# A change to a kernel

A Trainium2 kernel in raw Bass. Each change is traced through the code before it is run; then its result is given, and at the end why.

## The inputs

From the reference program:

~~~python
D_MODEL = 1024
BATCH = 1
SEQ = 2048
DEPTH = 1
DEC_BATCH = 8
DEC_SEQ = 1
PAST_LEN = 16384
PAGE_SIZE = 128
N_HEADS = 8
N_KV_HEADS = 2
HEAD_DIM = 64
Q_GROUP = N_HEADS // N_KV_HEADS
ATTN_DIM = N_HEADS * HEAD_DIM
KV_DIM = N_KV_HEADS * HEAD_DIM
WINDOW = 128
ATTN_BLOCK = WINDOW
ROPE_THETA = 10000.0
ATTN_SCALE = HEAD_DIM ** -0.5
CONV_CH = D_MODEL - ATTN_DIM
CONV_WIDTH = 31
MIX_DIM = ATTN_DIM + CONV_CH
IN_DIM = ATTN_DIM + 2 * KV_DIM + 2 * CONV_CH
N_GROUPS = 4
EXPERTS_PER_GROUP = 8
N_EXPERTS = N_GROUPS * EXPERTS_PER_GROUP
TOP_K_IN_GROUP = 2
D_FF_EXPERT = 256
DISPATCH_BLOCK = 128
LN_EPS = 1e-5
NEG_INF = -1e30
ALPHA = (2.0 * DEPTH) ** 0.25
BETA = (8.0 * DEPTH) ** -0.25
kernel_name = "hymba_swa_sink_conformer_hiermoe_step"
_drawn_inputs = setup_inputs
def setup_inputs(seed: int = 0) -> dict:
    key = jax.random.key(seed)
    ks = jax.random.split(key, 24)
    def nrm(k, shape, scale):
        return jax.random.normal(k, shape, jnp.float32) * scale
    col_scale = jnp.ones((IN_DIM,), jnp.float32).at[ATTN_DIM + KV_DIM:ATTN_DIM + 2 * KV_DIM].set(BETA)
    return {
        "x_prompt": nrm(ks[0], (BATCH, SEQ, D_MODEL), 1.0),
        "x_sample": nrm(ks[1], (DEC_BATCH, DEC_SEQ, D_MODEL), 1.0),
        "cache_k": nrm(ks[2], (DEPTH, DEC_BATCH, WINDOW, N_KV_HEADS, HEAD_DIM), 1.0),
        "cache_v": nrm(ks[3], (DEPTH, DEC_BATCH, WINDOW, N_KV_HEADS, HEAD_DIM), 0.5),
        "state_conv": nrm(ks[4], (DEPTH, DEC_BATCH, CONV_WIDTH - 1, CONV_CH), 0.5),
        "w_in": nrm(ks[5], (DEPTH, D_MODEL, IN_DIM), D_MODEL ** -0.5) * col_scale,
        "b_in": nrm(ks[6], (DEPTH, IN_DIM), 0.02),
        "sinks": nrm(ks[7], (DEPTH, N_HEADS), 1.0),
        "conv_w": nrm(ks[8], (DEPTH, CONV_WIDTH, CONV_CH), CONV_WIDTH ** -0.5),
        "conv_b": nrm(ks[9], (DEPTH, CONV_CH), 0.02),
        "ln_conv_g": 1.0 + nrm(ks[10], (DEPTH, CONV_CH), 0.05),
        "ln_conv_b": nrm(ks[11], (DEPTH, CONV_CH), 0.02),
        "w_out": nrm(ks[12], (DEPTH, MIX_DIM, D_MODEL), MIX_DIM ** -0.5) * BETA,
        "b_out": nrm(ks[13], (DEPTH, D_MODEL), 0.02),
        "ln1_g": 1.0 + nrm(ks[14], (DEPTH, D_MODEL), 0.05),
        "ln1_b": nrm(ks[15], (DEPTH, D_MODEL), 0.02),
        "w_router_group": nrm(ks[16], (DEPTH, D_MODEL, N_GROUPS), D_MODEL ** -0.5),
        "w_router_expert": nrm(ks[17], (DEPTH, D_MODEL, N_GROUPS, EXPERTS_PER_GROUP), D_MODEL ** -0.5),
        "w1": nrm(ks[18], (DEPTH, N_EXPERTS, D_MODEL, D_FF_EXPERT), D_MODEL ** -0.5),
        "w3": nrm(ks[19], (DEPTH, N_EXPERTS, D_MODEL, D_FF_EXPERT), D_MODEL ** -0.5),
        "w2": nrm(ks[20], (DEPTH, N_EXPERTS, D_FF_EXPERT, D_MODEL), D_FF_EXPERT ** -0.5) * BETA,
        "ln2_g": 1.0 + nrm(ks[21], (DEPTH, D_MODEL), 0.05),
        "ln2_b": nrm(ks[22], (DEPTH, D_MODEL), 0.02),
    }
def setup_inputs(seed=0):
    import zlib
    import numpy as np
    out = dict(_drawn_inputs(seed))
    spreads = {}
    factors = {'sinks': 59.807,
     'conv_b': 4.322,
     'ln_conv_g': 3.164,
     'ln_conv_b': 7.161,
     'ln2_b': 2.834,
     'b_out': 3.217}
    for name, (base, spread) in spreads.items():
        noise = np.random.default_rng([zlib.crc32(name.encode()), seed]).standard_normal(out[name].shape)
        drawn = base * np.exp(spread * noise) if base else spread * noise
        out[name] = __import__('jax').numpy.asarray(drawn.astype(out[name].dtype))
    for name, factor in factors.items():
        out[name] = (out[name] * factor).astype(out[name].dtype)
    return out
~~~

## The kernel

This version passes the check below. Parts that the changes do not touch are left out, as marked.

~~~python
from contextlib import ExitStack
import numpy as np
import concourse.bass as bass
from concourse import mybir
F32 = mybir.dt.float32
I32 = mybir.dt.int32
U32 = mybir.dt.uint32
ALU = mybir.AluOpType
ACT = mybir.ActivationFunctionType
AX = mybir.AxisListType.X
P = 128
D = 1024
SEQ = 2048
DEC = 8
HEADS, KVH, HD = 8, 2, 64
G = HEADS // KVH
HALF = HD // 2
AD = HEADS * HD
# ... lines 19 to 23 left out
NG, EPG = 4, 8
NE = NG * EPG
# ... lines 26 to 29 left out
NEG = -1e30
PAST = 16384
QKV = AD + 2 * KVD
KD = D // P
# ... lines 34 to 36 left out
PAIRS = 2 * TOK
U = P // 2
NU = (PAIRS + NE * U - 2) // U
NB = -(-NU // 2)
RING = 3
WR = 4
WCOLS = 2 * KD * FF + 2 * D
WINS = SEQ // 32
SPAN = 32 + TAPS - 1
CHUNKS = 16
MAXC = -(-TOK // P)
NBT = 2 * NB
assert NBT <= P
UN = 6
CAP = MAXC * P
# ... lines 52 to 87 left out
def laid_out(inputs):
# ... lines 89 to 102 left out
    attn = w_out[0:AD].reshape(KVH, G, HD, D).transpose(0, 2, 1, 3).reshape(P, G, D)
# ... lines 104 to 107 left out
    toe = np.zeros((CHUNKS, P, 8, 2, 2, 32), np.float32)
    channel = np.arange(CH).reshape(2, 2, CHUNKS, 8)
# ... lines 110 to 113 left out
    got["toe"] = toe.reshape(CHUNKS, P, 1024)
# ... lines 115 to 120 left out
    got["slots"] = empty_slots()
    got["zeros"] = np.zeros((P, D), np.float32)
    return {f"in_{name}": np.ascontiguousarray(value, dtype=np.float32) for name, value in got.items()}
def after(eng, sem, tile, per=1):
    if isinstance(tile, int) and tile < 0:
        return
    eng.wait_ge(sem, (tile + 1) * per)
SEMS = """const_in params_in wc_in0 wc_in1 wc_in2 wqkv_in w_out_in xt_in0 xt_in1 g_init ln1_in pad_in
pe_x c_ev sig_ok u_ok u_st ug_in toe_in0 toe_in1
pe_q q_ev kv_ev rope_q rope_k pe_T T_ev pe_scA pe_scB scA_ev scB_ev nmA_ok nmB_ok expA_ok expB_ok pA_ok pB_ok
pe_fA pe_fB ptA_ev ptB_ev pe_vB at_ev at_st pe_cv cv_ev cvd_st0 cvd_st1
cn_in0 cn_in1 am_in0 am_in1 xr_in0 xr_in1 bx_ok xb_ok cstat_ok cnm_ok z_ev pe_z zl_ok zs_ok mix_ok
pe_o0 pe_o1 o0_ev o1_ev lstat_ok lrs_ok dg_ok lz_ok h_ok h_out0 h_out1 pe_hT hT_ev pe_ro ro_ev ro_nm ro_e1 ro_d ro_e2
oh_ok pe_rk rk_ev slot_ok sc_out0 sc_out1 last_out s_cache s_kc s_row s_vs s_state
pe_sA sA_ev pe_sB pe_sC sm_ok s_exp s_p pe_sD sD_ev pe_sF s_fin sconv_ok pe_sN sN_ev
slots_in dummy_out tab_build pe_tab eids_ok idx_ok tab_in0 tab_in1 tab_in2
wu0_ok wu1_ok wd_ok pe_mid xg_in0 xg_in1 xg_in2 w0_ld w1_ld w2_ld y_out pe_xg pe_up pe_gT pe_dn xgT_ev a_sig g_ok gT_ev y_ev0 y_ev1
ln2_in c_in0 c_in1 c_in2 c_in3 c_in4 c_ve c_rs c_dg c_z c_y c_out
""".split()
def layer(nc, a, o, scratch):
    with ExitStack() as ctx:
        s = {n: ctx.enter_context(nc.semaphore(n)) for n in SEMS}
        def sb(name, cols, dt=F32, rows=P):
            return ctx.enter_context(nc.sbuf_tensor(name, [rows, cols], dt))
# ... lines 145 to 147 left out
        h_dram, acc_dram, slots_dram, u_dram, conv_dram, at_dram = scratch
# ... lines 149 to 161 left out
        C = {n: const[:, x:y] for n, (x, y) in _c.items()}
        ident = C["ident"]
# ... lines 164 to 178 left out
        def take(cols):
            at = used[0]
# ... lines 181 to 189 left out
        smA = view(take(G * 2 * P), i=G, s=2 * P)
        smB = view(take(G * 2 * P), i=G, s=2 * P)
        ptA = view(take(G * 2 * P), i=G, w=2, t=P)
        ptB = view(take(G * 2 * P), i=G, w=2, t=P)
        V = [take(KVD) for _ in range(3)]
        qT = view(take(AD), g=G, t=P)
# ... lines 196 to 222 left out
        NROW = DEC * (TAPS - 1) // 2
        mx, nm, rs, es, dd, li = (sm[:, 8 * i:8 * i + 8] for i in range(6))
# ... lines 225 to 238 left out
        bank_T = ctx.enter_context(nc.psum_tensor("bank_T", [P, 1024], F32))
        bank_S = ctx.enter_context(nc.psum_tensor("bank_S", [P, 1024], F32))
# ... lines 241 to 244 left out
        T8 = view(bank_T[:, :], k=KD, t=P)
        CA, CG = (P0, M0), (P1, M1)
        OUT = ((P0[:, :], P1[:, :]), (bank_S[:, 0:512], bank_S[:, 512:]))
        UP = [P0, P1, M1]
        used[0] = 0
        xg = [take(D) for _ in range(RING)]
# ... lines 251 to 255 left out
        ye = take(RING * D)
        tab = view(sb("tab", 2 * UN)[:, :], j=UN, w=2)
# ... lines 258 to 265 left out
        block_i = sb("block_i", 3 * NBT + 4 * UN, I32)
        idx = sb("idx", UN, I32)
# ... lines 268 to 276 left out
        CONV_IN = list(range(NT + 1))
        QKV_IN = [NT] + list(range(NT))
        OUT_IN = [NT] + list(range(NT))
        LOADS = CONV_IN + QKV_IN
# ... lines 281 to 289 stand in the diff
        def mix_of(c):
            return mixT[c % 2] if OUT_IN[c] < NT else mix_sT
        @block.sync
        def _(sp):
# ... lines 294 to 323 left out
            sp.dma_start(slots_dram, a["slots"]).then_inc(s["slots_in"], 16)
            for rows in (h_dram, acc_dram):
                for i in range(2):
                    sp.dma_start(rows[TOK + i * P:TOK + (i + 1) * P, :], a["zeros"]).then_inc(s["dummy_out"], 16)
            sp.dma_start(u_dram[TAPS - 1 + SEQ:, :], a["zeros"][0:2, 0:CH]).then_inc(s["dummy_out"], 16)
# ... lines 329 to 351 left out
            for step in range(STEPS):
# ... lines 353 to 375 left out
                if step == CHUNKS:
                    sp.wait_ge(s["cv_ev"], CHUNKS)
                    dst = conv_dram.rearrange("(w i) (c h p) -> c h i w p", i=32, c=2, h=2)
                    for part, (lo, hi) in enumerate(((0, 16), (16, WINS))):
                        for h in range(2):
                            for c in range(2):
                                at = h * 64 + c * 32
                                sp.dma_start(dst[c, h][:, lo:hi, :], conv_sb[at:at + 32, lo:hi, :]).then_inc(s[f"cvd_st{part}"], 16)
                        if part == 0:
                            sp.wait_ge(s["pe_cv"], CHUNKS)
# ... lines 386 to 391 left out
            def load(e, i, q):
                at, nat = q * WCOLS, q * EPG + i
                for m, name in enumerate(("w1", "w3", "w2")):
                    k = 2 if name == "w2" else KD
                    cols = D if name == "w2" else FF
                    if not isinstance(e, int):
                        sp.wait_ge(s["eids_ok"], 1)
# ... lines 399 to 401 left out
                    sp.dma_start(wmem[:, at:at + k * cols], src).then_inc(s[f"w{m}_ld"], 16)
# ... lines 403 to 412 left out
            def load_attn(c):
# ... lines 414 to 418 left out
                sp.dma_start(mixT[c % 2][:, 0:G, :].rearrange("p g t -> p (g t)"), at_dram[tile]).then_inc(s[f"am_in{c % 2}"], 16)
# ... lines 420 to 455 left out
            sp.wait_ge(s["eids_ok"], 1)
            n_blocks = sp.value_load(nblk_i[0:1, :], min_val=PAIRS // P + 1, max_val=NB)
            def replace(e, i, q):
                done = sp.value_load(cum_i[0:1, bass.ds(e - WR, 1)], min_val=1, max_val=NB + 1)
                sp.wait_ge(s["eids_ok"], 1)
# ... lines 461 to 465 left out
            sp.wait_ge(s["y_out"], 16 * n_blocks)
# ... lines 467 to 474 left out
            for sem, v in (("last_out", 3), ("s_kc", 3), ("s_row", 3), ("c_out", NT + 1), ("h_out0", NT + 2),
                           ("h_out1", NT)):
                sp.wait_ge(s[sem], 16 * v)
        @block.tensor
        def _(pe):
            mm, tr = nc.tensor.matmul, nc.tensor.transpose
            def conv_in(i):
# ... lines 482 to 484 left out
                for k in range(KD):
                    if i == 0 and k in (0, 2, 5):
                        pe.wait_ge(s[f"wc_in{(0, 2, 5).index(k)}"], 16)
                    mm(CA[i % 2][0:n, :], lhs[:, k, :], w_conv[:, k, 0:CH], start=(k == 0), stop=(k == KD - 1))
                    last = mm(CG[i % 2][0:n, :], lhs[:, k, :], w_conv[:, k, CH:], start=(k == 0), stop=(k == KD - 1))
# ... lines 490 to 492 left out
            def project_in(dst, load, c0, c1, sem):
                lhs, n = xT_of(load), rows_of(LOADS[load])
                for k in range(KD):
                    last = mm(dst[0:n, 0:c1 - c0], lhs[:, k, :], w_qkv[:, k, c0:c1], start=(k == 0), stop=(k == KD - 1))
                last.then_inc(sem, 1)
# ... lines 498 to 517 stand in the diff
                for w in range(2):
                    key_tile = t if w == t % 2 else t - 1
                    for kv in range(KVH):
                        last = mm(M0[kv * HD:(kv + 1) * HD, half * 2 * P:(half + 1) * 2 * P],
                                  V[key_tile % 3][:, kv * HD:(kv + 1) * HD], pt4[:, :, kv, w, :],
                                  start=(w == 0), stop=(w == 1))
                return last
            def conv_part(chunk, part):
                if part == 0:
                    if chunk == 0:
                        pe.wait_ge(s["ug_in"], 16 * 4 * NT)
                        after(pe, s["c_ev"], NT)
                    pe.wait_ge(s[f"toe_in{chunk % 2}"], 16 * (chunk // 2 + 1))
                    after(pe, s["cv_ev"], chunk - 1)
                for slot in range(4 * part, 4 * part + 4):
                    for h in range(2):
                        channel = h * P + chunk * 8 + slot
                        last = mm(M1[h * 64:(h + 1) * 64, slot * 64:(slot + 1) * 64],
                                  toe[chunk % 2][0:2 * SPAN + 2, slot, h, :], ug[0:2 * SPAN + 2, :, channel],
                                  start=True, stop=True)
                if part == 1:
                    last.then_inc(s["pe_cv"], 1)
            def sample_piece(step):
                if step == 1:
# ... lines 542 to 545 left out
                    for b in range(DEC):
                        tr(T8[:, b, 0:WIN - 1], Ks[0:WIN - 1, b, :], ident[0:WIN - 1, 0:WIN - 1])
                    for g in range(G):
                        tr(M0[:, g * DEC:(g + 1) * DEC], q_r[0:DEC, g * P:(g + 1) * P], ident[0:DEC, 0:DEC])
                    for c in range(CC):
                        tr(M0[:, 64 + c * DEC:64 + (c + 1) * DEC], u[NT % 2][0:DEC, c * P:(c + 1) * P], ident[0:DEC, 0:DEC])
                    tr(M0[:, 96:96 + DEC], k_r[0:DEC, :], ident[0:DEC, 0:DEC])
                    for c in range(CC):
                        for i in range(2):
                            at = (c // 2) * 512 + (c % 2) * 2 * NROW + i * NROW
                            last = tr(bank_S[:, at:at + NROW], state_n[0:NROW, i, c * P:(c + 1) * P],
                                      ident[0:NROW, 0:NROW])
# ... lines 558 to 563 stand in the diff
                            dst = (M0[:, b * G:(b + 1) * G], bank_T[:, b * G:(b + 1) * G])[kv]
                            last = mm(dst, KsT[half, b, :], qTs[half, :, b], start=True, stop=True)
                    last.then_inc(s["pe_sB"], 1)
                elif step == 3:
                    pe.wait_ge(s["sA_ev"], 2)
                    tr(M0[0:64, 128:256], sT, ident).then_inc(s["pe_sC"], 1)
                elif step == 4:
                    pe.wait_ge(s["s_p"], 1)
                    tr(M0[:, 128:192], Ps, ident[0:64, 0:64]).then_inc(s["pe_sD"], 1)
                elif step == 5:
                    pe.wait_ge(s["sD_ev"], 1)
                    pe.wait_ge(s["s_vs"], 32)
                    for b in range(DEC):
                        last = mm(M0[:, 256 + b * HEADS:256 + (b + 1) * HEADS], Vs[:, b, :],
                                  PTs[:, b * HEADS:(b + 1) * HEADS], start=True, stop=True)
                    last.then_inc(s["pe_sF"], 1)
                elif step == 6:
                    pe.wait_ge(s["sconv_ok"], 1)
                    for c in range(CC):
                        last = tr(M0[0:DEC, c * P:(c + 1) * P], conv_s[:, c, :], ident)
                    last.then_inc(s["pe_sN"], 1)
            SAMPLE_DONE = {2: ("sA_ev", 2), 3: ("s_exp", 1), 4: ("sD_ev", 1), 5: ("s_fin", 1), 6: ("sN_ev", 1)}
            pe.wait_ge(s["const_in"], 16)
            pe.wait_ge(s["wqkv_in"], 16)
            after(pe, s["c_ev"], NT)
            for step in range(STEPS):
# ... lines 590 to 607 stand in the diff
                    project_in(P0, load, 0, AD, s["pe_q"])
                if 1 <= step <= 6:
# ... lines 610 to 618 stand in the diff
                if S:
                    if step in SAMPLE_DONE:
# ... lines 621 to 628 stand in the diff
                    after(pe, s["ptA_ev"], t)
                    after(pe, s["at_ev"], t - 1)
# ... lines 631 to 637 stand in the diff
                after(pe, s["zl_ok"], c - 1)
                for q in range(CC):
                    last = tr(M1[:, q * P:q * P + n], z[c % 2][0:n, q * P:(q + 1) * P], ident[0:n, 0:n])
                last.then_inc(s["pe_z"], 1)
            def project_out(c, half, sem):
                n = rows_of(OUT_IN[c])
                lhs = mix_of(c)
                for k in range(KD):
                    if k == 0 and half == 0 and OUT_IN[c] < NT:
                        pe.wait_ge(s[f"am_in{c % 2}"], 16 * ((c - 1) // 2 + 1))
                    if k == G and half == 0:
                        after(pe, s["mix_ok"], c)
                    last = mm(OUT[c % 2][half][0:n, :], lhs[:, k, :], w_out[:, k, half * 512:(half + 1) * 512],
                              start=(k == 0), stop=(k == KD - 1))
                last.then_inc(s[sem], 1)
            def turn_h(c):
# ... lines 654 to 656 left out
                for k in range(KD):
                    last = tr(T8[:, k, 0:n], r[c % 2][0:n, k::KD], ident[0:n, 0:n])
                last.then_inc(s["pe_hT"], 1)
            def router(c):
# ... lines 661 to 664 left out
                for k in range(KD):
                    last = mm(M0[0:n, 0:NG + NE], hT[:, k, 0:n], wr_v[:, k, :], start=(k == 0), stop=(k == KD - 1))
                last.then_inc(s["pe_ro"], 1)
            def rank(c):
# ... lines 669 to 672 left out
                mm(M0[:, 64 + NE:64 + 2 * NE], C["ones"][0:n, :], ohs[0:n, :], start=True, stop=True).then_inc(s["pe_rk"], 1)
# ... lines 674 to 694 left out
            pe.wait_ge(s["tab_build"], 1)
            for q in range(3):
                last = mm(M0[0:1, q * NBT:(q + 1) * NBT], block_q[0:NBT, q:q + 1], ident[0:NBT, 0:NBT],
# ... lines 698 to 700 left out
            last.then_inc(s["pe_tab"], 1)
            pe.wait_ge(s["eids_ok"], 1)
            n_blocks = pe.value_load(nblk_i[0:1, :], min_val=PAIRS // P + 1, max_val=NB)
            def turn(b, j, i):
                pe.wait_ge(s[f"xg_in{j}"], 16 * (i + 1))
                after(pe, s["xgT_ev"], b - 1)
                for k in range(KD):
                    last = tr(T8[:, k, :], xg[j][:, k::KD], ident)
                last.then_inc(s["pe_xg"], 1)
            def weights_at(b):
                return pe.value_load(block_i[0:1, bass.ds(2 * b + NBT, 1)], min_val=0, max_val=(WR - 1) * WCOLS)
            def up(b, j, i):
# ... lines 713 to 719 stand in the diff
                lower, upper = (UP[j][h * U:(h + 1) * U, :].rearrange("p (m f) -> p m f", m=2) for h in range(2))
                for k in range(KD):
                    if k % (KD // 2) == 0:
                        after(pe, s[f"wu{k // (KD // 2)}_ok"], b)
                    mm(lower, xgT[:, k, 0:U], both[:, k], start=(k == 0), stop=(k == KD - 1))
                    last = mm(upper, xgT[:, k, U:P], w_up[:, k], start=(k == 0), stop=(k == KD - 1))
# ... lines 726 to 728 left out
            def turn_g(b):
                after(pe, s["g_ok"], b)
                after(pe, s["gT_ev"], b - 1)
                for k in range(2):
# ... lines 733 to 739 stand in the diff
                after(pe, s["wd_ok"], b)
                for half in range(2):
                    cols = slice(half * 512, (half + 1) * 512)
                    for k in range(2):
                        mm(bank_S[0:U, cols], gT[:, k, 0:U], wmem[:, bass.ds(off + 2 * KD * FF + k * D + half * 512, 512)],
                           start=(k == 0), stop=(k == 1))
                        last = mm(bank_S[U:P, cols], gT[:, k, U:P], w_dn[:, k, cols], start=(k == 0), stop=(k == 1))
                last.then_inc(s["pe_dn"], 1)
            turn(0, 0, 0)
            for b in range(RING):
# ... lines 750 to 752 left out
                turn(b + 1, (b + 1) % RING, (b + 1) // RING)
                if b:
                    down(b - 1)
            with pe.Fori(1, NB // RING) as i:
                for j in range(RING):
                    b = i * RING + j
                    with pe.If(b < n_blocks):
                        up(b, j, i)
                    with pe.If(b - 1 < n_blocks):
                        turn_g(b - 1)
                    with pe.If(b + 1 < n_blocks):
                        turn(b + 1, (j + 1) % RING, i + (j + 1) // RING)
                    with pe.If(b - 1 < n_blocks):
                        down(b - 1)
            with pe.If(NB - 1 < n_blocks):
# ... lines 768 to 770 left out
        def _(act):
            fn = nc.scalar.activation
# ... lines 773 to 778 left out
            for i, tile in enumerate(CONV_IN):
                n = rows_of(tile)
                after(act, s["c_ev"], i)
                fn(cgb[i % 2][0:n, :], cgb[i % 2][0:n, :], ACT.Sigmoid).then_inc(s["sig_ok"], 1)
            def exps(smx, c0, sem_in, sem_out, t):
                after(act, sem_in, t)
                for i in range(G):
                    fn(smx[:, i, :], smx[:, i, :], ACT.Exp, bias=nm[:, c0 + i:c0 + i + 1], scale=SCALE,
                       accum_out=rs[:, c0 + i:c0 + i + 1])
                fn(es[:, c0:c0 + G], dd[:, c0:c0 + G], ACT.Exp).then_inc(sem_out, 1)
            def sample_piece(step):
                if step == 1:
                    act.wait_ge(s["pe_sA"], 1)
                    for c in range(CC):
                        at = (c // 2) * 512 + (c % 2) * 2 * NROW
# ... lines 794 to 797 left out
                    fn(qTs.rearrange("p g b -> p (g b)"), M0[:, 0:32], ACT.Copy).then_inc(s["sA_ev"], 1)
                elif step == 2:
                    act.wait_ge(s["pe_sB"], 1)
                    sT4 = view(sT, b=DEC, kv=KVH, g=G)
                    for kv, bank in enumerate((M0[:, 0:DEC * G], bank_T[:, 0:DEC * G])):
                        last = fn(sT4[:, :, kv, :], view(bank, b=DEC, g=G), ACT.Copy)
                    last.then_inc(s["sA_ev"], 1)
                elif step == 3:
                    act.wait_ge(s["sm_ok"], 1)
                    fn(Ps, M0[0:64, 128:256], ACT.Exp, bias=s_nm, scale=SCALE, accum_out=s_rs)
                    fn(s_es, s_dd, ACT.Exp).then_inc(s["s_exp"], 1)
                elif step == 4:
                    act.wait_ge(s["pe_sD"], 1)
                    fn(PTs, M0[:, 128:192], ACT.Copy).then_inc(s["sD_ev"], 1)
                elif step == 5:
                    act.wait_ge(s["pe_sF"], 1)
                    o_v = M0[:, 256:256 + 64].rearrange("p (b kv g) -> p kv g b", b=DEC, kv=KVH)
                    fn(mix_sT[0:HD, 0:G], o_v[0:HD, 0], ACT.Copy)
                    fn(mix_sT[HD:P, 0:G], o_v[HD:P, 1], ACT.Copy).then_inc(s["s_fin"], 1)
                elif step == 6:
                    act.wait_ge(s["pe_sN"], 1)
                    fn(cn[0][0:DEC, :], M0[0:DEC, :], ACT.Copy).then_inc(s["sN_ev"], 1)
            for step in range(STEPS):
                t = step - 2
                S, VB = 0 <= t < NT, 0 <= t - 1 < NT
                if S:
# ... lines 824 to 826 left out
                    fn(qT.rearrange("p g t -> p (g t)"), bank_S[:, 0:AD], ACT.Copy)
                    fn(kT2[:, (t % 2) * P:(t % 2 + 1) * P], bank_S[:, AD:AD + P], ACT.Copy).then_inc(s["T_ev"], 1)
                if VB:
                    after(act, s["pe_vB"], t - 1)
                    after(act, s["at_st"], t - 2, per=16)
# ... lines 832 to 841 stand in the diff
                    after(act, s["pe_cv"], step)
                    fn(conv_sb[:, :, step * 8:step * 8 + 8], M1[:, :].rearrange("p (j w) -> p w j", j=8),
# ... lines 844 to 850 stand in the diff
                after(act, s["pe_z"], c - 2)
                fn(z[c % 2][0:n, :], cn[c % 2][0:n, :], ACT.Identity, bias=cnm[c % 2][0:n, :],
                   scale=crs[c % 2][0:n, :]).then_inc(s["z_ev"], 1)
            def swish_conv(c):
                n = rows_of(OUT_IN[c])
                after(act, s["zl_ok"], c)
                fn(zsig[:, :, 0:n], zlin[:, :, 0:n], ACT.Sigmoid).then_inc(s["zs_ok"], 1)
            def scale_h(c):
# ... lines 859 to 861 left out
                fn(r[c % 2][0:n, :], r[c % 2][0:n, :], ACT.Copy, scale=lrs[0:n, :]).then_inc(s["lz_ok"], 1)
            def gate_exps(c):
                n = rows_of(OUT_IN[c])
                after(act, s["ro_nm"], c)
                fn(eg4[0:n, :], lg8[0:n, 0:NG], ACT.Exp, bias=ngm[0:n, :], scale=1.0, accum_out=gsum[0:n, :]).then_inc(s["ro_e1"], 1)
                after(act, s["ro_d"], c)
                fn(re2[0:n, :], rd[0:n, :], ACT.Exp).then_inc(s["ro_e2"], 1)
            def turned_h(c):
# ... lines 870 to 872 left out
                fn(hT[:, :, 0:n], T8[:, :, 0:n], ACT.Copy).then_inc(s["hT_ev"], 1)
# ... lines 874 to 887 left out
            act.wait_ge(s["eids_ok"], 1)
            act.wait_ge(s["sc_out0"], 32 * (NT // 2 + 1))
            act.wait_ge(s["sc_out1"], 32 * (NT // 2))
            n_blocks = act.value_load(nblk_i[0:1, :], min_val=PAIRS // P + 1, max_val=NB)
            def slots(b, j6):
                for h in range(2):
                    at = act.value_load(block_i[0:1, bass.ds(2 * b + h + 2 * NBT, 1)], min_val=0, max_val=NE * CAP - U)
                    act.dma_start(tab[h * U:(h + 1) * U, j6], slots_dram[bass.ds(at, U), :]).then_inc(s[f"tab_in{j6 % RING}"], 16)
            def turned(b):
                after(act, s["pe_xg"], b)
                after(act, s["pe_up"], b - 1)
                fn(xgT.rearrange("p k t -> p (k t)"), bank_T[:, :], ACT.Copy).then_inc(s["xgT_ev"], 1)
            def gated(b, j):
                after(act, s["pe_up"], b)
                after(act, s["g_ok"], b - 1)
                fn(sg, UP[j][:, 0:FF], ACT.Sigmoid).then_inc(s["a_sig"], 1)
            def result(b, j, j6):
                after(act, s["pe_dn"], b + 1)
                after(act, s["y_out"], b - RING, per=16)
                fn(ye[:, j * D:j * D + 512], bank_S[:, 0:512], ACT.Copy, scale=tab[:, j6, 1:2]).then_inc(s["y_ev0"], 1)
            def second_unit(b):
                loaded = act.value_load(block_i[0:1, bass.ds(2 * b + 1, 1)], min_val=16, max_val=16 * NE)
                off = act.value_load(block_i[0:1, bass.ds(2 * b + 1 + NBT, 1)], min_val=0, max_val=(WR - 1) * WCOLS)
                return loaded, off
            def copy_up(b, part):
                loaded, off = second_unit(b)
                for m in range(2):
                    act.wait_ge(s[f"w{m}_ld"], loaded)
                if part == 0:
                    after(act, s["pe_mid"], b - 1)
                else:
                    after(act, s["pe_up"], b - 1)
                ks = slice(part * KD // 2, (part + 1) * KD // 2)
                src = wmem[:, bass.ds(off, 2 * KD * FF)].rearrange("p (m k f) -> p m k f", m=2, k=KD)[:, :, ks, :]
                fn(w_up.rearrange("p k m f -> p m k f")[:, :, ks, :], src, ACT.Copy).then_inc(s[f"wu{part}_ok"], 1)
            def copy_down(b):
                loaded, off = second_unit(b)
# ... lines 925 to 960 stand in the diff
                act.wait_ge(s["c_rs"], 1 + group_of(t))
                zz = out_t[0:n, t]
                fn(zz, zz, ACT.Copy, scale=c_rs[0:n, t:t + 1]).then_inc(s["c_z"], 1)
        @block.vector
        def _(v):
            tt, ts, stt = nc.vector.tensor_tensor, nc.vector.tensor_scalar, nc.vector.scalar_tensor_tensor
            cp, ttr = nc.vector.tensor_copy, nc.vector.tensor_tensor_reduce
            v.memset(lg8, NEG)
# ... lines 969 to 974 left out
            for i, tile in enumerate(CONV_IN):
                n, b = rows_of(tile), i % 2
                after(v, s["pe_x"], i)
                tt(cgb[b][0:n, :], CG[b][0:n, :], b_in[0:n, QKV + CH:], ALU.add)
                after(v, s["u_st"], i - 2, per=16)
                tt(u[b][0:n, :], CA[b][0:n, :], b_in[0:n, QKV:QKV + CH], ALU.add).then_inc(s["c_ev"], 1)
# ... lines 981 to 983 left out
            def softmax_max(half, smx, sem_pe, sem_ev, sem_nm, sem_flip, t):
                after(v, sem_pe, t)
                after(v, sem_flip, t - 1)
                cp(carry, nsink[:, 0:1])
                v.drain()
# ... lines 989 to 995 stand in the diff
                v.drain()
                tt(dd[:, c0:c0 + G], nm[:, c0:c0 + G], nsink[:, c0:c0 + G], ALU.subtract).then_inc(sem_nm, 1)
            def softmax_norm(half, smx, sem_exp, sem_ok, t):
                after(v, sem_exp, t)
                c0 = half * G
                tt(li[:, c0:c0 + G], rs[:, c0:c0 + G], es[:, c0:c0 + G], ALU.add)
                v.drain()
                nc.vector.reciprocal(li[:, c0:c0 + G], li[:, c0:c0 + G])
                v.drain()
                for i in range(G):
                    last = ts(smx[:, i, :], smx[:, i, :], li[:, c0 + i:c0 + i + 1], None, ALU.mult)
                last.then_inc(sem_ok, 1)
            def rotate(dst, c0, heads, tile):
                n = rows_of(tile)
                cs = C["rope"][0:n, tile * 2 * HALF:(tile + 1) * 2 * HALF].rearrange("p (w i) -> p w i", w=2)
                cols = slice(c0, c0 + heads * HD)
# ... lines 1012 to 1018 left out
                return tt(d4[:, :, 1, :], c4[:, :, 1, :], s4[:, :, 0, :], ALU.add)
            def sample_conv():
# ... lines 1021 to 1024 left out
                for c in range(CC):
                    nc.vector.tensor_reduce(conv_s[:, c, :], prod[:, c], AX, ALU.add)
                v.drain()
                for c in range(CC):
                    last = ts(conv_s[:, c, :], conv_s[:, c, :], cw[:, c, TAPS:TAPS + 1], None, ALU.add)
# ... lines 1030 to 1037 left out
            def sample_norm():
                v.wait_ge(s["s_exp"], 1)
                tt(s_li, s_rs, s_es, ALU.add)
# ... lines 1041 to 1044 left out
            for step in range(STEPS):
                t = step - 2
                I, S = step <= NT, 0 <= t < NT
                tile = QKV_IN[step] if I else None
# ... lines 1049 to 1054 stand in the diff
                    v.drain()
                    if step == 1:
                        v.wait_ge(s["pe_sA"], 1)
# ... lines 1058 to 1071 stand in the diff
                    dst = v_s if tile == NT else V[tile % 3]
                    tt(dst[0:n, :], P1[0:n, KVD:2 * KVD], b_in[0:n, AD + KVD:QKV], ALU.add).then_inc(s["kv_ev"], 1)
                    v.drain()
# ... lines 1075 to 1082 stand in the diff
                n, b = rows_of(OUT_IN[c]), c % 2
                if OUT_IN[c] == NT:
                    v.wait_ge(s["sN_ev"], 1)
                else:
# ... lines 1087 to 1091 left out
            def gain_conv(c):
                n = rows_of(OUT_IN[c])
                after(v, s["pe_z"], c)
                for q in range(CC):
                    last = ts(zlin[:, q, 0:n], M1[:, q * P:q * P + n], cw[:, q, TAPS + 1:TAPS + 2],
                              cw[:, q, TAPS + 2:TAPS + 3], ALU.mult, ALU.add)
                last.then_inc(s["zl_ok"], 1)
            def mix_conv(c):
# ... lines 1100 to 1102 left out
                tt(mix_of(c)[:, G:KD, 0:n], zlin[:, :, 0:n], zsig[:, :, 0:n], ALU.mult).then_inc(s["mix_ok"], 1)
            def add_half(c, half):
                n, b = rows_of(OUT_IN[c]), c % 2
                cols = slice(512 * half, 512 * (half + 1))
                if half == 0:
# ... lines 1108 to 1111 left out
                after(v, s[f"pe_o{half}"], c)
                stt(r[b][0:n, cols], xb[b][0:n, cols], ALPHA, OUT[b][half][0:n, :], ALU.mult, ALU.add
                    ).then_inc(s[f"o{half}_ev"], 1)
# ... lines 1115 to 1124 left out
            def route_top(c):
# ... lines 1126 to 1155 left out
                tt(ohs[0:n, :], oh1[c % 2][0:n, :], oh2[c % 2][0:n, :], ALU.add).then_inc(s["oh_ok"], 1)
# ... lines 1157 to 1170 left out
            def route_rank(c):
# ... lines 1172 to 1175 left out
                tt(counts[:, :], counts[:, :], M0[:, 64 + NE:64 + 2 * NE], ALU.add).then_inc(s["rk_ev"], 1)
# ... lines 1177 to 1180 left out
                stt(slot_i[b][0:n, :], e2s[b][0:n, :], float(CAP), r2s[0:n, :], ALU.mult, ALU.add).then_inc(s["slot_ok"], 1)
# ... lines 1182 to 1230 left out
            ts(block_q[0:NBT, 2:3], at_e[0:NBT, :], float(U), None, ALU.mult).then_inc(s["tab_build"], 1)
# ... lines 1232 to 1235 left out
            v.wait_ge(s["pe_tab"], 1)
            cp(block_i[0:1, 0:3 * NBT], M0[0:1, 0:3 * NBT]).then_inc(s["eids_ok"], 1)
            v.drain()
            n_blocks = v.value_load(nblk_i[0:1, :], min_val=PAIRS // P + 1, max_val=NB)
# ... lines 1240 to 1245 left out
            def turned(b):
                after(v, s["pe_gT"], b)
                after(v, s["pe_dn"], b)
                cp(gT.rearrange("p k t -> p (k t)"), M0[:, 0:FF]).then_inc(s["gT_ev"], 1)
            def result(b, j, j6):
                after(v, s["pe_dn"], b + 1)
                after(v, s["y_out"], b - RING, per=16)
                ts(ye[:, j * D + 512:(j + 1) * D], bank_S[:, 512:], tab[:, j6, 1:2], None, ALU.mult).then_inc(s["y_ev1"], 1)
# ... lines 1254 to 1284 left out
        def _(g):
# ... lines 1286 to 1293 left out
            def hold_ge(sem, value):
                g.wait_ge(sem, value)
                if not isinstance(value, int):
                    col[0] += 1
                    gtt(tick[:, col[0]:col[0] + 1], tick[:, 0:1], tick[:, 0:1], ALU.add)
            def hold(sem, tile):
                if isinstance(tile, int):
                    after(g, sem, tile)
                else:
                    hold_ge(sem, tile + 1)
# ... lines 1304 to 1317 left out
            def rstd_h(c):
                n = rows_of(OUT_IN[c])
                after(g, s["lstat_ok"], c)
                gts(lve[0:n, :], lmv[0:n, 1:2], EPS, None, ALU.add)
                g.drain()
                gtt(lrs[0:n, :], lve[0:n, :], C["mhalf"][0:n, :], ALU.pow).then_inc(s["lrs_ok"], 1)
            def bias_x(c):
                n, b = rows_of(OUT_IN[c]), c % 2
                g.wait_ge(s[f"xr_in{b}"], 16 * (c // 2 + 1))
                gtt(xb[b][0:n, :], xb[b][0:n, :], bx[0:n, :], ALU.add).then_inc(s["xb_ok"], 1)
            def scatter(c):
                n, b = rows_of(OUT_IN[c]), c % 2
                if c == 0:
                    g.wait_ge(s["slots_in"], 16)
                after(g, s["slot_ok"], c)
                for k in range(2):
                    g.indirect_dma_start(slots_dram, bass.IndirectOffsetOnAxis(ap=slot_i[b][0:n, k:k + 1], axis=0),
                                         slot_v[b][0:n, 2 * k:2 * k + 2], None).then_inc(s[f"sc_out{b}"], 16)
            def bias_h(c):
                n = rows_of(OUT_IN[c])
                after(g, s["lz_ok"], c)
                gtt(r[c % 2][0:n, :], r[c % 2][0:n, :], ln_b[0:n, :], ALU.add).then_inc(s["h_ok"], 1)
# ... lines 1340 to 1350 left out
                    rstd_h(c)
                    bias_h(c)
            hold_ge(s["eids_ok"], 1)
            hold_ge(s["h_out0"], 16 * (NT + 2))
            hold_ge(s["h_out1"], 16 * NT)
            hold_ge(s["dummy_out"], 80)
            n_blocks = g.value_load(nblk_i[0:1, :], min_val=PAIRS // P + 1, max_val=NB)
            def gather(b, j, j6, i):
                hold_ge(s[f"tab_in{j}"], 32 * (i * (UN // RING) + j6 // RING + 1))
                hold(s["pe_xg"], b - RING)
                gcp(idx[:, j6:j6 + 1], tab[:, j6, 0:1]).then_inc(s["idx_ok"], 1)
                hold_ge(s["idx_ok"], b + 1)
                g.indirect_dma_start(xg[j], None, h_dram,
                                     bass.IndirectOffsetOnAxis(ap=idx[:, j6:j6 + 1], axis=0)).then_inc(s[f"xg_in{j}"], 16)
            def add_rows(b, j, j6):
                hold(s["y_ev0"], b)
                hold(s["y_ev1"], b)
                if not isinstance(b, int) or b:
# ... lines 1369 to 1385 stand in the diff
                g.wait_ge(s[f"w{m}_ld"], 16 * NE)
            for t in range(NT + 1):
                for q, (lo, hi) in enumerate(RSTD):
                    if t == max(0, lo - 1):
# ... lines 1390 to 1394 left out
                gtt(out_t[0:n, t], out_t[0:n, t], ln_b[0:n, :], ALU.add).then_inc(s["c_y"], 1)
# ... lines 1396 to 1402 left out
OUTS = {
    "y_prompt": ((SEQ, D), (1, SEQ, D)), "y_sample": ((DEC, D), (DEC, 1, D)),
    "new_k_prompt": ((WIN, KVD), (1, 1, WIN, KVH, HD)), "new_v_prompt": ((WIN, KVD), (1, 1, WIN, KVH, HD)),
    "new_conv_prompt": ((TAPS - 1, CH), (1, 1, TAPS - 1, CH)),
    "new_k_sample": ((DEC, WIN, KVD), (1, DEC, WIN, KVH, HD)),
    "new_v_sample": ((DEC, WIN, KVD), (1, DEC, WIN, KVH, HD)),
    "new_conv_sample": ((DEC, TAPS - 1, CH), (1, DEC, TAPS - 1, CH)),
}
def kernel(**inputs):
# ... lines 1412 to 1419 left out
    h_dram = nc.dram_tensor("h_rows", (TOK + 2 * P, D), F32, kind="Internal").ap()
    acc_dram = nc.dram_tensor("sum_rows", (TOK + 2 * P, D), F32, kind="Internal").ap()
    slots_dram = nc.dram_tensor("slot_rows", (NE * CAP, 2), F32, kind="Internal").ap()
    u_dram = nc.dram_tensor("u_rows", (SEQ + 32, CH), F32, kind="Internal").ap()
    conv_dram = nc.dram_tensor("conv_rows", (SEQ, CH), F32, kind="Internal").ap()
    at_dram = nc.dram_tensor("attn_cols", (NT, P, AD), F32, kind="Internal").ap()
# ... lines 1426 to 1428 left out
~~~

## The check

Each version is built for the chip and then run in the instruction-level simulator with its race detector on. The run must end, and the outputs must be finite and agree with the reference within bounds. A version can fail by a data race, a semaphore race, a deadlock, NaN or inf, wrong values, a read of memory that it has not written, or a refusal by the build. The simulator fills memory that was never written with NaN and refuses most reads of bytes that still belong to an earlier tile. The race detector takes semaphore waits and drains, with what follows from them, as order. Queue order serves between TensorE's matmuls and transposes, except in the row-tile case below; on another engine it does not order a compute instruction's write after an earlier compute instruction's read, whatever the distance. It also counts as data races, when nothing orders them, two engines on one PSUM bank and 32-partition quadrant, reads included; two matmuls from different row tiles of one tiling mode into one bank and quadrant; and two Pool instructions in which different Q7 cores both read or both write the same 16 partitions, the cores being counted from each operand's start partition. A wait on an engine's compute instruction covers its earlier compute instructions. Most reads of SBUF or PSUM bytes last written under another tensor's name are refused, padding included.

## Change 1, to the kernel above

~~~diff
--- before.py
+++ after.py
@@ -281,9 +281,9 @@
         STEPS = NT + 3
         def rows_of(tile):
             return DEC if tile == NT else P
-        def set_bank(i):
+        def set_bank(half, i):
             at = (i % KVH) * 4 * P + (i // KVH) * 2 * P
-            return bank_S[:, at:at + 2 * P]
+            return (bank_S, bank_T)[half][:, at:at + 2 * P]
         def xT_of(load):
             buf = xT[load % 2]
             return view(buf, k=KD, t=P) if LOADS[load] < NT else view(buf[:, 0:KD * DEC], k=KD, t=DEC)
@@ -498,20 +498,21 @@
             def turn_qk(t):
                 after(pe, s["rope_q"], t + 1)
                 after(pe, s["rope_k"], t + 1)
-                after(pe, s["scB_ev"], t - 1)
+                after(pe, s["ptB_ev"], t - 1)
                 for g in range(G):
                     tr(bank_S[:, g * P:(g + 1) * P], q_r[:, g * P:(g + 1) * P], ident)
                 tr(bank_S[:, AD:AD + P], k_r, ident).then_inc(s["pe_T"], 1)
             def scores(half, sem):
                 for i in range(4):
                     gg, kv = divmod(i, KVH)
-                    last = mm(set_bank(i), qT[kv * HD:(kv + 1) * HD, 2 * half + gg, :],
+                    last = mm(set_bank(half, i), qT[kv * HD:(kv + 1) * HD, 2 * half + gg, :],
                               kT2[kv * HD:(kv + 1) * HD, :], start=True, stop=True)
                 last.then_inc(sem, 1)
-            def flip(sm_h, sem):
+            def flip(bank, sm_h, sem):
                 for i in range(4):
                     for w in range(2):
-                        last = tr(T8[:, 2 * i + w, :], sm_h[:, i, w * P:(w + 1) * P], ident)
+                        at = (2 * i + w) * P
+                        last = tr(bank[:, at:at + P], sm_h[:, i, w * P:(w + 1) * P], ident)
                 last.then_inc(sem, 1)
             def values(t, half, pt):
                 pt4 = pt.rearrange("p (g kv) w t -> p g kv w t", kv=KVH)
@@ -558,6 +559,7 @@
                     last.then_inc(s["pe_sA"], 1)
                 elif step == 2:
                     pe.wait_ge(s["sA_ev"], 1)
+                    after(pe, s["scB_ev"], step - 2)
                     for b in range(DEC):
                         for kv in range(KVH):
                             half = slice(kv * HD, (kv + 1) * HD)
@@ -590,18 +592,19 @@
                 t = step - 2
                 I, S, VB = step <= NT, 0 <= t < NT, 0 <= t - 1 < NT
                 load = NT + 1 + step
+                if step < CHUNKS:
+                    conv_part(step, 0)
                 if S:
                     if t == 0:
                         pe.wait_ge(s["sA_ev"], 1)
                     turn_qk(t)
-                if step < CHUNKS:
-                    conv_part(step, 0)
                 if VB:
                     after(pe, s["ptB_ev"], t - 1)
                     values(t - 1, 1, ptB).then_inc(s["pe_vB"], 1)
                 if S:
                     after(pe, s["T_ev"], t)
                     scores(0, s["pe_scA"])
+                    scores(1, s["pe_scB"])
                 if I:
                     pe.wait_ge(s[f"xt_in{load % 2}"], 16 * (load // 2 + 1))
                     after(pe, s["q_ev"], step - 1)
@@ -610,9 +613,6 @@
                     if VB:
                         after(pe, s["at_ev"], t - 1)
                     sample_piece(step)
-                if S:
-                    after(pe, s["scA_ev"], t)
-                    scores(1, s["pe_scB"])
                 if I:
                     after(pe, s["kv_ev"], step - 1)
                     project_in(P1, load, AD, QKV, s["pe_x"])
@@ -621,8 +621,8 @@
                         name, count = SAMPLE_DONE[step]
                         pe.wait_ge(s[name], count)
                     after(pe, s["pA_ok"], t)
-                    after(pe, s["ptB_ev"], t - 1)
-                    flip(smA, s["pe_fA"])
+                    after(pe, s["scB_ev"], t)
+                    flip(bank_T, smA, s["pe_fA"])
                 if step < CHUNKS:
                     conv_part(step, 1)
                 if S:
@@ -631,7 +631,8 @@
                     after(pe, s["kv_ev"], t + 1)
                     values(t, 0, ptA)
                     after(pe, s["pB_ok"], t)
-                    flip(smB, s["pe_fB"])
+                    after(pe, s["scA_ev"], t)
+                    flip(bank_S, smB, s["pe_fB"])
             def turn_z(c):
                 n = rows_of(OUT_IN[c])
                 after(pe, s["z_ev"], c)
@@ -713,7 +714,7 @@
                 loaded = pe.value_load(block_i[0:1, bass.ds(2 * b, 1)], min_val=16, max_val=16 * NE)
                 off = weights_at(b)
                 after(pe, s["xgT_ev"], b)
-                for m in range(3):
+                for m in range(2):
                     pe.wait_ge(s[f"w{m}_ld"], loaded)
                 after(pe, s["g_ok"], b - RING)
                 both = wmem[:, bass.ds(off, 2 * KD * FF)].rearrange("p (m k f) -> p k m f", m=2, k=KD)
@@ -733,7 +734,9 @@
                     last = tr(M0[:, k * P:(k + 1) * P], gu[:, k::2], ident)
                 last.then_inc(s["pe_gT"], 1)
             def down(b):
+                loaded = pe.value_load(block_i[0:1, bass.ds(2 * b, 1)], min_val=16, max_val=16 * NE)
                 off = weights_at(b)
+                pe.wait_ge(s["w2_ld"], loaded)
                 after(pe, s["gT_ev"], b)
                 after(pe, s["y_ev0"], b - 1)
                 after(pe, s["y_ev1"], b - 1)
@@ -832,10 +835,10 @@
                     fn(at_sb, M0[:, :], ACT.Copy).then_inc(s["at_ev"], 1)
                 if S:
                     exps(smA, 0, s["nmA_ok"], s["expA_ok"], t)
+                    exps(smB, G, s["nmB_ok"], s["expB_ok"], t)
                 if 1 <= step <= 6:
                     sample_piece(step)
                 if S:
-                    exps(smB, G, s["nmB_ok"], s["expB_ok"], t)
                     after(act, s["pe_fA"], t)
                     fn(ptA.rearrange("p i w t -> p (i w t)"), bank_T[:, :], ACT.Copy).then_inc(s["ptA_ev"], 1)
                 if step < CHUNKS:
@@ -844,7 +847,7 @@
                        ACT.Copy).then_inc(s["cv_ev"], 1)
                 if S:
                     after(act, s["pe_fB"], t)
-                    fn(ptB.rearrange("p i w t -> p (i w t)"), bank_T[:, :], ACT.Copy).then_inc(s["ptB_ev"], 1)
+                    fn(ptB.rearrange("p i w t -> p (i w t)"), bank_S[:, :], ACT.Copy).then_inc(s["ptB_ev"], 1)
             def normal_conv(c):
                 n = rows_of(OUT_IN[c])
                 after(act, s["cnm_ok"], c)
@@ -925,36 +928,35 @@
                 act.wait_ge(s["w2_ld"], loaded)
                 after(act, s["pe_dn"], b)
                 fn(big[:, 2 * KD * FF:WCOLS], wmem[:, bass.ds(off + 2 * KD * FF, 2 * D)], ACT.Copy).then_inc(s["wd_ok"], 1)
-            for b in range(RING):
+            for b in range(RING + 1):
                 slots(b, b)
             copy_up(0, 0)
             copy_up(0, 1)
             turned(0)
             for b in range(UN):
+                gated(b, b % RING)
+                turned(b + 1)
                 copy_up(b + 1, 0)
-                gated(b, b % RING)
                 copy_up(b + 1, 1)
-                turned(b + 1)
                 if b:
                     result(b - 1, (b - 1) % RING, b - 1)
                 copy_down(b)
-                slots(b + RING, (b + RING) % UN)
+                slots(b + RING + 1, (b + RING + 1) % UN)
             with act.Fori(1, (NB + UN) // UN) as i:
                 for j in range(UN):
                     b = i * UN + j
-                    with act.If(b + 1 < n_blocks):
-                        copy_up(b + 1, 0)
                     with act.If(b < n_blocks):
                         gated(b, j % RING)
                     with act.If(b + 1 < n_blocks):
+                        turned(b + 1)
+                        copy_up(b + 1, 0)
                         copy_up(b + 1, 1)
-                        turned(b + 1)
                     with act.If(b - 1 < n_blocks):
                         result(b - 1, (j - 1) % RING, (j - 1) % UN)
                     with act.If(b < n_blocks):
                         copy_down(b)
-                    with act.If(b + RING < n_blocks):
-                        slots(b + RING, (j + RING) % UN)
+                    with act.If(b + RING + 1 < n_blocks):
+                        slots(b + RING + 1, (j + RING + 1) % UN)
             for t in range(NT + 1):
                 n = rows_of(t)
                 act.wait_ge(s["c_dg"], t + 1)
@@ -989,7 +991,7 @@
                 mask = C["band_first"] if t == 0 else C["band_odd"] if t % 2 else C["band_even"]
                 c0 = half * G
                 for i in range(G):
-                    last = ttr(smx[:, i, :], set_bank(i), mask, 1.0, 3 * NEG, ALU.add, ALU.max, mx[:, c0 + i:c0 + i + 1])
+                    last = ttr(smx[:, i, :], set_bank(half, i), mask, 1.0, 3 * NEG, ALU.add, ALU.max, mx[:, c0 + i:c0 + i + 1])
                 last.then_inc(sem_ev, 1)
                 v.drain()
                 stt(nm[:, c0:c0 + G], mx[:, c0:c0 + G], -SCALE, nsink[:, c0:c0 + G], ALU.mult, ALU.min)
@@ -1049,6 +1051,8 @@
                 n = rows_of(tile)
                 if S:
                     softmax_max(0, smA, s["pe_scA"], s["scA_ev"], s["nmA_ok"], s["pe_fA"], t)
+                    softmax_max(1, smB, s["pe_scB"], s["scB_ev"], s["nmB_ok"], s["pe_fB"], t)
+                    softmax_norm(0, smA, s["expA_ok"], s["pA_ok"], t)
                 if I:
                     after(v, s["pe_q"], step)
                     tt(qk[0:n, 0:AD], P0[0:n, :], b_in[0:n, 0:AD], ALU.add).then_inc(s["q_ev"], 1)
@@ -1058,14 +1062,12 @@
                     if S:
                         after(v, s["pe_T"], t)
                     rotate(q_r, 0, HEADS, tile).then_inc(s["rope_q"], 1)
-                if S:
-                    softmax_norm(0, smA, s["expA_ok"], s["pA_ok"], t)
                 if step == 3:
                     sample_max()
                 if step == 4:
                     sample_norm()
                 if S:
-                    softmax_max(1, smB, s["pe_scB"], s["scB_ev"], s["nmB_ok"], s["pe_fB"], t)
+                    softmax_norm(1, smB, s["expB_ok"], s["pB_ok"], t)
                 if I:
                     after(v, s["pe_x"], NT + 1 + step)
                     tt(qk[0:n, AD:], P1[0:n, 0:KVD], b_in[0:n, AD:AD + KVD], ALU.add)
@@ -1075,8 +1077,6 @@
                     if step == 1:
                         v.wait_ge(s["s_row"], 48)
                     rotate(k_r, AD, KVH, tile).then_inc(s["rope_k"], 1)
-                if S:
-                    softmax_norm(1, smB, s["expB_ok"], s["pB_ok"], t)
                 if step == 1:
                     sample_conv()
             def conv_stats(c):
@@ -1369,17 +1369,17 @@
                     hold_ge(s["y_out"], 16 * b)
                 g.indirect_dma_start(acc_dram, bass.IndirectOffsetOnAxis(ap=idx[:, j6:j6 + 1], axis=0),
                                      ye[:, j * D:(j + 1) * D], None, compute_op=ALU.add).then_inc(s["y_out"], 16)
-            gather(0, 0, 0, 0)
-            gather(1, 1, 1, 0)
+            for b in range(RING):
+                gather(b, b, b, 0)
             for b in range(UN):
-                gather(b + 2, (b + 2) % RING, (b + 2) % UN, (b + 2) // UN)
+                gather(b + RING, b % RING, (b + RING) % UN, (b + RING) // UN)
                 if b:
                     add_rows(b - 1, (b - 1) % RING, b - 1)
             with g.Fori(1, (NB + UN) // UN) as i:
                 for j in range(UN):
                     b = i * UN + j
-                    with g.If(b + 2 < n_blocks):
-                        gather(b + 2, (j + 2) % RING, (j + 2) % UN, i + (j + 2) // UN)
+                    with g.If(b + RING < n_blocks):
+                        gather(b + RING, j % RING, (j + RING) % UN, i + (j + RING) // UN)
                     with g.If(b - 1 < n_blocks):
                         add_rows(b - 1, (j - 1) % RING, (j - 1) % UN)
             for m in range(3):
~~~

### Trace

1. Hunks in order.
- `set_bank(half, i)` puts half 0 in bank_S and half 1 in bank_T.
- `turn_qk` waits ptB_ev(t-1). `flip` takes a bank.
- Sample step 2 adds a scB_ev wait.
- PE step order: conv_part part 0 goes first and both `scores` are back to back. flip A goes to bank_T behind scB_ev, flip B to bank_S behind scA_ev.
- `up` drops w2_ld and `down` gains it.
- ACT: exps B moves earlier, and ptB is copied from bank_S.
- ACT expert loop: `slots` runs RING+1 ahead (tab, tab_in0..2), and gated/turned move before copy_up.
- DVE: `softmax_max(1)` and the norms are reordered.
- Pool: `gather` runs RING ahead instead of 2 (xg, idx).

2. Score banks. `at` is 0, 512, 256, 768 for i = 0..3, so kv=0 uses the first 2 KiB bank and kv=1 the second. Could two row tiles meet in one bank? The kv row tile selects the bank within each half, so they do not. Both outputs are 256 columns at 128 partitions, which is legal.

3. bank_S over tile t.
- turn_qk(t) waits ptB_ev >= t, which is ACT's read of flip B(t-1).
- ACT copies q and k and raises T_ev. scores(0) follows `after(pe, s["T_ev"], t)`.
- DVE reads and raises scA_ev. flip B waits `after(pe, s["scA_ev"], t)`, and ACT then waits pe_fB.

At step 18, values(15,1) waits ptB_ev(15) before any later use of bank_S as OUT. Every pair is ordered.

4. bank_T over tile t. scores(1) overwrites flip A(t-1). Was ACT's read finished? PE passed `after(pe, s["ptA_ev"], t)` in the previous step. flip A(t) waits scB_ev(t).

At step 2, scores(1) writes bank_T, then the sample score of kv=1 writes bank_T columns 0..31. The added wait is scB_ev >= 1, so the DVE read and the earlier row tiles are done. flip A then waits sA_ev >= 2. Step 1's Ks transposes in bank_T are covered by sA_ev >= 1, which PE waits for before turn_qk(0). Closed.

5. qT and kT2. ACT overwrites them for t after pe_T(t). That increment comes after scores(1)(t-1) on PE, so the wait covers the reads. Dropping scB_ev from turn_qk exposes nothing here.

6. A cycle at the early steps?
- Step 2: DVE needs pe_scA and pe_scB, both issued before PE's sample wait. ACT's exps need nmA_ok and nmB_ok, which follow on DVE. norm(0) needs expA_ok. None leads back.
- Step 3: PE transposes sT after the scores and DVE's sample_max follows norm(0). ACT waits sm_ok only after both exps.
- Step 10: conv_part(10,0) waits cv_ev(9). ACT raises it in step 9 after ptA(7), whose flip PE has already issued.

SP's toe loading is in lines left out, and the printed lines give no return path.

7. DVE scratch. The halves use columns 0..3 and 4..7 of nm, mx, dd and li. `softmax_max(1)` overwrites smB after pe_fB(t-1). nm B was read by exps B(t-1), which norm(1)(t-1) waited for as expB_ok. The two rotates keep drains between them: norm(1)'s when S holds, and the printed `v.drain()` after kv_ev always.

8. Weights. `up` reads 2*KD*FF columns, which are w1 and w3 and are covered by m = 0, 1. `down` reads the w2 part after `pe.wait_ge(s["w2_ld"], loaded)` with the same index 2b. The data is covered.

9. ACT order in the expert loop, b = 10. gated waits pe_up(10). turned(11) waits pe_xg(11), which PE issues after turn_g(9). turn_g(9) needs g_ok(9) and gT_ev(9), already fed by ACT trip 9. result(9) needs down(9), whose wd_ok(9) came at the end of trip 9. No cycle.

10. Pool. gather(b+3) writes idx column (b+3)%6, last used by add_rows(b-3). Is that DMA done? add_rows(b-2), issued before it, held y_out >= 16*(b-2), which counts blocks 0..b-3. For gather(6), add_rows(1) held 16, so block 0 is done. xg[b%3] is guarded by pe_xg(b). Counts agree: block 3 waits tab_in0 >= 64. Closed.

11. tab columns. slots(b+4) overwrites column (b-2)%6. DVE's result(b-2) raised y_ev1, which down(b-1) waited for, and ACT waited for that pe_dn in result(b-1). Closed.

12. tab_in counts in steady state. slots(b+4) increments tab_in((b+1)%3), whose previous user is slots(b+1). ACT has passed turned(b+1), so pe_xg(b+1), hence xg_in and gather(b+1)'s tab_in wait, came first. Ordered.

13. tab_in in the prologue.
- `for b in range(RING + 1): slots(b, b)` runs b = 0, 1, 2, 3 with no wait between.
- slots(0,0) issues two DMAs of +16 on tab_in0. slots(3,3) issues two more on tab_in(3%3) = tab_in0.
- gather(0,0,0,0) waits 32*(0+0+1) = 32.

Does anything hold slots(3) until that wait has passed? ACT's first wait that depends on gather(0) is `turned(0)`, which comes after the loop. copy_up sits after it too. The earlier waits, eids_ok and sc_out, say nothing about tab_in0.

So four DMAs, 64 increments in total, are in flight against a wait for 32. The Trainium skill's DMA page says that completion is not FIFO per issuing engine, and that two DMAs in flight on one semaphore can satisfy a wait before the earlier has landed. Sharing the ACT queue therefore gives no order. The old prologue stopped at slots(2), one block per semaphore, and slots(3) came after turned(1).

14. Consequence. The wait for 32 can be met by block 3's increments while part of tab column 0 is still unwritten, and gather(0) then copies it into idx. The shared count itself is the first thing a detector can name. The uninitialised read would need an actual reordering of the DMAs.

15. Weighing. The attention rewrite closes bank by bank, and Pool's deeper gather closes through y_out. The fault left is tab_in0 in the ACT prologue, present on every schedule because no printed line orders slots(3) behind gather(0)'s wait. The forecast is a semaphore race. The doubt is whether same-queue DMA increments are treated as ordered.

Verdict before the run: it fails with a semaphore race (chance of passing: 17 in 100).

### Result

The version failed with a semaphore race.

~~~text
SemaphoreRace: Activation (I-5353) increments semaphore 214:tab_in0 from 32 to 48 and is not ordered after Pool (I-10636)'s wait for it >= 32, which can be met by Activation (I-5269) (incremented it to 16), Activation (I-5283) (incremented it to 32) and also by Activation (I-5283) (incremented it to 32) and this update: on hardware the wait may pass after either.
~~~

## Trying a fix

Step 13 already found this fault. I-5269 and I-5283 are ACT's two `slots(0, 0)` DMAs on tab_in0, and I-5353 is the first DMA of `slots(3, 3)`, from 32 to 48. Pool's I-10636 is the wait in `gather(0, 0, 0, 0)`. A repair can put `slots(3, 3)` behind it.

~~~diff
--- before.py
+++ after.py
@@ -929,9 +929,10 @@
                 after(act, s["pe_dn"], b)
                 fn(big[:, 2 * KD * FF:WCOLS], wmem[:, bass.ds(off + 2 * KD * FF, 2 * D)], ACT.Copy).then_inc(s["wd_ok"], 1)
-            for b in range(RING + 1):
+            for b in range(RING):
                 slots(b, b)
             copy_up(0, 0)
             copy_up(0, 1)
             turned(0)
+            slots(RING, RING)
             for b in range(UN):
                 gated(b, b % RING)
~~~

`turned(0)` waits pe_xg for block 0, which follows xg_in0 and so Pool's wait for 32. The moved `slots(RING, RING)` therefore increments tab_in0 after it. ACT still runs four blocks ahead, and `gather(3, ...)` still finds 64. No cycle appears: `turned(0)` needs only block 0's slots. The remaining risk is a fault that this one hid, chiefly w2_ld, whose loads stand partly in lines left out. A pass is likely. Chance of passing: 84 in 100.

The patched version passed the check.

The pass bears out that block 3's DMAs were the fault and that the w2_ld doubt hid no failure in this check; the patched version was not run on a chip. The patch cures the fault: `slots(RING, RING)` follows `turned(0)`, so its increments come after Pool's wait. It gives up only the start of block 3's slot load ahead of `turned(0)`. The trips keep their depth.

## Why change 1 failed

The Trainium skill's DMA page gives the rule: two DMAs in flight on one semaphore can meet a wait early, so each slot in flight needs its own. Before the change the prologue stopped at `slots(2, 2)`, one block per semaphore, and issued block 3 only after `turned(1)`.

A chip would be exposed too (not run): Pool could copy a partly loaded tab column into `idx` and gather rows by it.

The trace in hindsight. The forecast was right, and step 13 decided it. One detail is false: step 9 has `turn_g(9)` need `gT_ev(9)`, but `after(pe, s["gT_ev"], b - 1)` makes it `gT_ev(8)`; `gT_ev(9)` is raised only after `turn_g(9)`. The step's finding of no cycle does not depend on it.

The result settles step 15's doubt: DMA increments from one queue are not taken as ordered. Step 12's finding that steady-state reuse is ordered fits the code, since `turned(b + 1)` precedes the `slots` call for b+4, and the patched version passes with those trips unchanged. Step 14's early copy of column 0 was not shown by a run.

Step 6 rested partly on left-out lines for the toe loading, as it says. The patched version keeps the attention reordering that steps 2 to 7 closed. The trace named no second fault, and the run of the patched version showed none.

To carry over. When a prefetch is deepened by one block, compare its depth with the number of semaphores its DMAs rotate over. Check, in the prologue as well as in the loop, that before the issuing engine increments a semaphore again it passes a wait implying either the earlier consumer's wait or the increments which that wait counted.
